# Reordering of the query/key norm, gate and score steps in the mixer's interleaved schedule

A Trainium2 kernel in raw Bass, reviewed for correctness before it was run.

## The reference

~~~python
import math
import jax
import jax.numpy as jnp
from jax import lax
import numpy as np
D_MODEL = 1024
BATCH = 1
SEQ = 256
DEPTH = 2
DEC_BATCH = 8
DEC_SEQ = 8
PAST_LEN = 2048
PAGE_SIZE = 128
N_META = 16
GDN_HEADS = 4
GDN_DK = 128
GDN_DV = 128
GDN_QK_W = GDN_HEADS * GDN_DK
GDN_V_W = GDN_HEADS * GDN_DV
GDN_CONV = 4
GDN_CONV_CH = 2 * GDN_QK_W + GDN_V_W
CHUNK = 64
SC_CH = D_MODEL - GDN_V_W
SC_CONV = 3
D_FF = 2816
NORM_EPS = 1e-6
L2_EPS = 1e-6
OFF_Q = 0
OFF_K = OFF_Q + GDN_QK_W
OFF_V = OFF_K + GDN_QK_W
OFF_Z = OFF_V + GDN_V_W
OFF_BETA = OFF_Z + GDN_V_W
OFF_A = OFF_BETA + GDN_HEADS
OFF_B = OFF_A + GDN_HEADS
OFF_C = OFF_B + SC_CH
OFF_H = OFF_C + SC_CH
PROJ_W = OFF_H + SC_CH
kernel_name = "hymba_gdn_shortconv_macaron_step"
def rms_norm(x, gain):
    xf = x.astype(jnp.float32)
    y = xf * lax.rsqrt(jnp.mean(xf * xf, axis=-1, keepdims=True) + NORM_EPS)
    return (y * gain.astype(jnp.float32)).astype(x.dtype)
def l2_normalize(x):
    return x * lax.rsqrt(jnp.sum(x * x, axis=-1, keepdims=True) + L2_EPS)
def causal_dw_conv(x_ext, w):
    width = w.shape[0]
    t = x_ext.shape[1] - width + 1
    out = x_ext[:, 0:t] * w[0]
    for i in range(1, width):
        out = out + x_ext[:, i:i + t] * w[i]
    return out
def swiglu(x, w_gate, w_up, w_down):
    return (jax.nn.silu(x @ w_gate) * (x @ w_up)) @ w_down
def gdn_chunks(q, k, v, beta, g, s0, chunk):
    bsz, t, h, _ = q.shape
    n = t // chunk
    def blocks(a):
        return jnp.moveaxis(a.reshape((bsz, n, chunk) + a.shape[2:]), 3, 1)
    qb, kb, vb, bb, gb = blocks(q), blocks(k), blocks(v), blocks(beta), blocks(g)
    G = jnp.cumsum(gb, axis=-1)
    idx = jnp.arange(chunk)
    strict = idx[:, None] > idx[None, :]
    incl = idx[:, None] >= idx[None, :]
    diff = G[..., :, None] - G[..., None, :]
    d_strict = jnp.exp(jnp.where(strict, diff, -jnp.inf))
    d_incl = jnp.exp(jnp.where(incl, diff, -jnp.inf))
    kk = jnp.einsum('bhnid,bhnjd->bhnij', kb, kb)
    tmat = bb[..., :, None] * kk * d_strict + jnp.eye(chunk, dtype=jnp.float32)
    u = lax.linalg.triangular_solve(tmat, bb[..., None] * vb, left_side=True, lower=True)
    w = lax.linalg.triangular_solve(tmat, (bb * jnp.exp(G))[..., None] * kb, left_side=True, lower=True)
    qk = jnp.einsum('bhnid,bhnjd->bhnij', qb, kb) * d_incl
    q_dec = qb * jnp.exp(G)[..., None]
    k_tail = kb * jnp.exp(G[..., -1:] - G)[..., None]
    e_last = jnp.exp(G[..., -1])
    xs = tuple(jnp.moveaxis(a, 2, 0) for a in (q_dec, k_tail, u, w, qk, e_last))
    def step(s, inp):
        qd, kt, uc, wc, qkc, el = inp
        nv = uc - jnp.einsum('bhlk,bhkv->bhlv', wc, s)
        o = jnp.einsum('bhlk,bhkv->bhlv', qd, s) + jnp.einsum('bhij,bhjv->bhiv', qkc, nv)
        s = el[..., None, None] * s + jnp.einsum('bhlk,bhlv->bhkv', kt, nv)
        return s, o
    s, o = lax.scan(step, s0, xs)
    o = jnp.transpose(o, (1, 0, 3, 2, 4)).reshape(bsz, t, h, o.shape[-1])
    return o, s
def mixer(h, conv_gdn_buf, sconv_buf, s0, segments, w_in, w_out, conv_gdn, conv_sc, a_log, dt_bias, gdn_norm):
    bsz, t, _ = h.shape
    f32 = jnp.float32
    proj = h @ w_in
    qkv = proj[..., OFF_Q:OFF_Z]
    z = proj[..., OFF_Z:OFF_BETA]
    b_raw = proj[..., OFF_BETA:OFF_A]
    a_raw = proj[..., OFF_A:OFF_B]
    gate_b = proj[..., OFF_B:OFF_C]
    gate_c = proj[..., OFF_C:OFF_H]
    h_in = proj[..., OFF_H:PROJ_W]
    qkv_ext = jnp.concatenate([conv_gdn_buf.astype(qkv.dtype), qkv], axis=1)
    new_conv_gdn = qkv_ext[:, qkv_ext.shape[1] - (GDN_CONV - 1):]
    qkv = jax.nn.silu(causal_dw_conv(qkv_ext, conv_gdn)).astype(f32)
    q = l2_normalize(qkv[..., :GDN_QK_W].reshape(bsz, t, GDN_HEADS, GDN_DK)) * (GDN_DK ** -0.5)
    k = l2_normalize(qkv[..., GDN_QK_W:2 * GDN_QK_W].reshape(bsz, t, GDN_HEADS, GDN_DK))
    v = qkv[..., 2 * GDN_QK_W:].reshape(bsz, t, GDN_HEADS, GDN_DV)
    beta = jax.nn.sigmoid(b_raw.astype(f32))
    g = -jnp.exp(a_log.astype(f32)) * jax.nn.softplus(a_raw.astype(f32) + dt_bias.astype(f32))
    s = s0.astype(f32)
    outs = []
    start = 0
    for length, chunk in segments:
        sl = slice(start, start + length)
        o_seg, s = gdn_chunks(q[:, sl], k[:, sl], v[:, sl], beta[:, sl], g[:, sl], s, chunk)
        outs.append(o_seg)
        start += length
    o = jnp.concatenate(outs, axis=1) if len(outs) > 1 else outs[0]
    o = o * lax.rsqrt(jnp.mean(o * o, axis=-1, keepdims=True) + NORM_EPS) * gdn_norm.astype(f32)
    o = o * jax.nn.silu(z.astype(f32).reshape(bsz, t, GDN_HEADS, GDN_DV))
    o = o.reshape(bsz, t, GDN_V_W).astype(h.dtype)
    u = gate_c * h_in
    u_ext = jnp.concatenate([sconv_buf.astype(u.dtype), u], axis=1)
    new_sconv = u_ext[:, u_ext.shape[1] - (SC_CONV - 1):]
    y_sc = gate_b * causal_dw_conv(u_ext, conv_sc)
    out = jnp.concatenate([o, y_sc], axis=-1) @ w_out
    return out, s, new_conv_gdn, new_sconv
def trunk(x, state_gdn, cache_gdn_conv, cache_sconv, segments, w_in, w_out, conv_gdn, conv_sc,
          a_log, dt_bias, gdn_norm, norm_gains, ffn1_gate, ffn1_up, ffn1_down, ffn2_gate, ffn2_up, ffn2_down):
    states, convs, sconvs = [], [], []
    for l in range(DEPTH):
        ng = norm_gains[l]
        x = x + 0.5 * rms_norm(swiglu(rms_norm(x, ng[0]), ffn1_gate[l], ffn1_up[l], ffn1_down[l]), ng[1])
        mix, s, cg, cs = mixer(rms_norm(x, ng[2]), cache_gdn_conv[l], cache_sconv[l], state_gdn[l], segments,
                               w_in[l], w_out[l], conv_gdn[l], conv_sc[l], a_log[l], dt_bias[l], gdn_norm[l])
        x = x + rms_norm(mix, ng[3])
        x = x + 0.5 * rms_norm(swiglu(rms_norm(x, ng[4]), ffn2_gate[l], ffn2_up[l], ffn2_down[l]), ng[5])
        states.append(s)
        convs.append(cg)
        sconvs.append(cs)
    return x, jnp.stack(states), jnp.stack(convs), jnp.stack(sconvs)
def setup_inputs(seed: int = 0) -> dict:
    key = jax.random.key(seed)
    ks = jax.random.split(key, 20)
    nrm = jax.random.normal
    dt = jnp.exp(jax.random.uniform(ks[9], (DEPTH, GDN_HEADS), minval=math.log(1e-3), maxval=math.log(1e-1)))
    return {
        "x_prompt": nrm(ks[0], (BATCH, SEQ, D_MODEL), jnp.float32),
        "x_sample": nrm(ks[1], (DEC_BATCH, DEC_SEQ, D_MODEL), jnp.float32),
        "state_gdn": 0.1 * nrm(ks[2], (DEPTH, DEC_BATCH, GDN_HEADS, GDN_DK, GDN_DV), jnp.float32),
        "cache_gdn_conv": nrm(ks[3], (DEPTH, DEC_BATCH, GDN_CONV - 1, GDN_CONV_CH), jnp.float32),
        "cache_sconv": nrm(ks[4], (DEPTH, DEC_BATCH, SC_CONV - 1, SC_CH), jnp.float32),
        "meta_tokens": nrm(ks[5], (N_META, D_MODEL), jnp.float32),
        "w_in": nrm(ks[6], (DEPTH, D_MODEL, PROJ_W), jnp.float32) * D_MODEL ** -0.5,
        "w_out": nrm(ks[7], (DEPTH, D_MODEL, D_MODEL), jnp.float32) * D_MODEL ** -0.5,
        "conv_gdn": nrm(ks[8], (DEPTH, GDN_CONV, GDN_CONV_CH), jnp.float32) * GDN_CONV ** -0.5,
        "conv_sc": nrm(ks[10], (DEPTH, SC_CONV, SC_CH), jnp.float32) * SC_CONV ** -0.5,
        "a_log": jnp.log(jax.random.uniform(ks[11], (DEPTH, GDN_HEADS), minval=1.0, maxval=16.0)),
        "dt_bias": dt + jnp.log(-jnp.expm1(-dt)),
        "gdn_norm": 1.0 + 0.01 * nrm(ks[12], (DEPTH, GDN_DV), jnp.float32),
        "norm_gains": 1.0 + 0.01 * nrm(ks[13], (DEPTH, 6, D_MODEL), jnp.float32),
        "ffn1_gate": nrm(ks[14], (DEPTH, D_MODEL, D_FF), jnp.float32) * D_MODEL ** -0.5,
        "ffn1_up": nrm(ks[15], (DEPTH, D_MODEL, D_FF), jnp.float32) * D_MODEL ** -0.5,
        "ffn1_down": nrm(ks[16], (DEPTH, D_FF, D_MODEL), jnp.float32) * D_FF ** -0.5,
        "ffn2_gate": nrm(ks[17], (DEPTH, D_MODEL, D_FF), jnp.float32) * D_MODEL ** -0.5,
        "ffn2_up": nrm(ks[18], (DEPTH, D_MODEL, D_FF), jnp.float32) * D_MODEL ** -0.5,
        "ffn2_down": nrm(ks[19], (DEPTH, D_FF, D_MODEL), jnp.float32) * D_FF ** -0.5,
    }
def reference(x_prompt, x_sample, state_gdn, cache_gdn_conv, cache_sconv, meta_tokens, w_in, w_out,
              conv_gdn, conv_sc, a_log, dt_bias, gdn_norm, norm_gains, ffn1_gate, ffn1_up, ffn1_down,
              ffn2_gate, ffn2_up, ffn2_down):
    weights = (w_in, w_out, conv_gdn, conv_sc, a_log, dt_bias, gdn_norm, norm_gains,
               ffn1_gate, ffn1_up, ffn1_down, ffn2_gate, ffn2_up, ffn2_down)
    bsz, seq, _ = x_prompt.shape
    meta = jnp.broadcast_to(meta_tokens.astype(x_prompt.dtype)[None], (bsz, N_META, D_MODEL))
    xp = jnp.concatenate([meta, x_prompt], axis=1)
    zero_state = jnp.zeros((DEPTH, bsz, GDN_HEADS, GDN_DK, GDN_DV), jnp.float32)
    zero_conv = jnp.zeros((DEPTH, bsz, GDN_CONV - 1, GDN_CONV_CH), x_prompt.dtype)
    zero_sconv = jnp.zeros((DEPTH, bsz, SC_CONV - 1, SC_CH), x_prompt.dtype)
    yp, state_p, conv_p, sconv_p = trunk(xp, zero_state, zero_conv, zero_sconv,
                                         ((N_META, N_META), (seq, CHUNK)), *weights)
    dec_seq = x_sample.shape[1]
    ys, state_s, conv_s, sconv_s = trunk(x_sample, state_gdn, cache_gdn_conv, cache_sconv,
                                         ((dec_seq, dec_seq),), *weights)
    y_prompt = yp[:, N_META:]
    return (y_prompt, ys, state_p.astype(state_gdn.dtype), conv_p, sconv_p,
            state_s.astype(state_gdn.dtype), conv_s, sconv_s)
_drawn_inputs = setup_inputs
def setup_inputs(seed=0):
    import zlib
    import numpy as np
    out = dict(_drawn_inputs(seed))
    spreads = {}
    factors = {}
    for name, (base, spread) in spreads.items():
        noise = np.random.default_rng([zlib.crc32(name.encode()), seed]).standard_normal(out[name].shape)
        drawn = base * np.exp(spread * noise) if base else spread * noise
        out[name] = jnp.asarray(drawn.astype(out[name].dtype))
    for name, factor in factors.items():
        out[name] = (out[name] * factor).astype(out[name].dtype)
    return out
~~~

## The kernel before

This version passed the check below.

Parts that the change does not touch are left out, as marked.

~~~python
import itertools
from contextlib import ExitStack
import numpy as np
import concourse.bass as bass
from concourse import mybir
F32 = mybir.dt.float32
F32R = mybir.dt.float32r
ALU = mybir.AluOpType
ACT = mybir.ActivationFunctionType
P = 128
DEPTH = 2
D_MODEL = 1024
KT = D_MODEL // P
HEADS = 4
N_PROMPT, N_META = 256, 16
SEQS, SEQ_T = 8, 8
N_SAMPLE = SEQS * SEQ_T
T = N_PROMPT + N_SAMPLE + N_META
TT = 3
TP = TT * P
C_TILE = 2
META_AT = N_SAMPLE
D_FF = 2816
FT = D_FF // P
DH = FT // 2
QKV_T = 12
GW, SW = 4, 3
EPS = 1e-6
BARRED = -1e4
G_HIST, S_HIST = GW - 1, SW - 1
G_SEQ0, S_SEQ0 = G_HIST + N_META + N_PROMPT, S_HIST + N_META + N_PROMPT
G_STEP, S_STEP = G_HIST + SEQ_T, S_HIST + SEQ_T
G_LEN, S_LEN = G_SEQ0 + SEQS * G_STEP, S_SEQ0 + SEQS * S_STEP
N_UP, N_DOWN, N_IN, N_OUT = FT, 2 * KT, 14, 4
A_LEN, D_LEN = 2 * KT * P, DH * P
AT_UP = (0, N_UP + N_DOWN + N_IN + N_OUT)
AT_DOWN = (N_UP, N_UP + N_DOWN + N_IN + N_OUT + N_UP)
AT_IN = N_UP + N_DOWN
AT_OUT = AT_IN + N_IN
CHUNKS = 2 * (N_UP + N_DOWN) + N_IN + N_OUT
FIRST_CHUNK = (AT_UP[0], AT_IN, AT_UP[1])
LAST_CHUNK = (AT_IN - 1, AT_UP[1] - 1, CHUNKS - 1)
LAST_BUT_ONE = (LAST_CHUNK[0] - 1, LAST_CHUNK[2] - 1)
SLOTS = 3
OUT_BANK = [2, 0, 1, 3]
PR_UP = (0, N_UP + N_DOWN + 2 * N_IN + 2 * N_OUT)
PR_DOWN = (N_UP, PR_UP[1] + N_UP)
PR_IN = N_UP + N_DOWN
PR_OUT = PR_IN + 2 * N_IN
PRODUCTS = 2 * (N_UP + N_DOWN) + 2 * N_IN + 2 * N_OUT
C_GAIN, C_CG, C_CS, C_GN = 0, 48, 96, 108
N_PAR = 109
MASKS = ["ident", "ones", "incl_full", "incl_seq", "same_seq", "bar_full", "bar_seq"]
SMALL_MASKS = ["pair", "ident", "lv2", "lv4", "lv8", "lv8_meta", "lv16"]
LEVELS = {0: [2, 4, 8, 16, 32, 64], 1: [2, 4, 8, 16, 32, 64], 2: [2, 4, 8]}
ORDER = [2, 0, 1]
PARTS = 3
PART_KT = [(0, 3), (3, 6), (6, KT)]
SQUARE = 32
QUAD = 32
READS = 2 * HEADS
TILES = [("qkv", n) for n in range(6)] + [("z", 0), ("qkv", 6), ("qkv", 7), ("z", 1), ("qkv", 8), ("z", 2), ("qkv", 9), ("z", 3),
                                         ("qkv", 10), ("qkv", 11)] + [("b", n) for n in range(4)]
for n in range(4):
    TILES += [("c", n), ("h", n)]
TILE_OF = {tile: i for i, tile in enumerate(TILES)}
HALVED = {c for c in range(CHUNKS) if not any(at <= c < at + N_DOWN for at in AT_DOWN)}
PIECE = list(itertools.accumulate([2 if c in HALVED else 1 for c in range(CHUNKS)], initial=0))
def end_of_chunk(c):
    if c < AT_IN:
        return c
    if c < AT_UP[1]:
        return PR_IN + 2 * (c - AT_IN) + 1
    return PR_UP[1] + c - AT_UP[1]
def chunk_length(c):
    return D_LEN if any(at <= c < at + N_DOWN for at in AT_DOWN) else A_LEN
FIRST_TILE = 4
HEAD = [
    ("entry",), ("gate_rows",), ("hi", 1, 0), ("evac", 0), ("tap", 0), ("hi", 1, 1), ("gate_read",), ("lo", 1, 0), ("gate_cols",),
    ("evac", 1), ("conv", 0),
]
BEHIND_PART = [
    [],
    [("evac", 2), ("evac", 3)],
    [],
    [("silu", 0), ("tap", 1), ("sq", 0), ("evac", 4), ("hi", 2, 0)],
    [],
    [("conv", 1), ("tap", 2)],
    [("gate_g",), ("silu", 1), ("tap", 3)],
    [("sq", 1), ("conv", 2), ("lo", 1, 1), ("conv", 3), ("silu", 2), ("hi", 2, 1), ("tap", 4), ("sq", 2), ("hi", 3, 0),
     ("lo", 2, 0), ("conv", 4), ("hi", 3, 1), ("evac", 5)],
    [("silu", 3), ("tap", 5), ("silu", 4), ("cum",), ("lo", 2, 1), ("sq", 3), ("evac", 6)],
    [("conv", 5)],
    [("qk_sum", 0), ("silu", 5)],
    [("qk_col", 0)],
    [("evac", 7), ("gb", 2), ("lo", 3, 0), ("tap", 7)],
    [("gb", 0)],
    [],
    [("lo", 3, 1)],
    [("sq", 4), ("evac", 8), ("hi", 4, 0), ("gb", 1)],
    [],
    [("tap", 8), ("sq", 5), ("conv", 7), ("lo", 4, 0), ("table",)],
    [("conv", 8), ("silu", 6), ("hi", 4, 1)],
    [],
    [("evac", 9), ("silu", 7), ("silu", 8), ("evac", 10), ("sq", 6), ("sq", 7), ("qk_sum", 1), ("qk", 2)],
    [("qk_col", 1), ("norms",), ("kk", 2), ("unit", 2), ("qk", 0), ("kk", 0), ("lo", 4, 1)],
    [("nt", 2), ("qk", 1), ("unit", 0), ("hi", 5, 0)],
    [],
    [("hi", 5, 1)],
    [("nt", 0), ("x", 2, 2), ("kk", 1), ("evac", 11)],
    [("lo", 5, 0), ("tap", 10)],
    [("evac", 12), ("unit", 1)],
    [("read", 0), ("x", 0, 2), ("y", 2, 2), ("silu", 9)],
    [("lo", 5, 1), ("mirror", 2, 2), ("read", 1), ("conv", 10), ("nt", 1), ("x", 2, 4)],
    [("silu", 10), ("y", 0, 2), ("y", 2, 4), ("hi", 6, 0), ("tap", 12), ("x", 1, 2)],
    [("hi", 6, 1), ("mirror", 0, 2), ("lo", 6, 0), ("x", 0, 4), ("y", 1, 2), ("y", 0, 4), ("hi", 7, 0), ("mirror", 1, 2)],
    [("x", 1, 4), ("mirror", 0, 4), ("x", 0, 8), ("conv", 12), ("read", 2), ("evac", 13)],
    [("silu", 11), ("y", 1, 4), ("mirror", 2, 4), ("silu", 12), ("evac", 14), ("x", 2, 8), ("y", 0, 8)],
    [("y", 2, 8), ("mirror", 2, 8), ("x", 0, 16), ("hi", 7, 1), ("lo", 6, 1), ("kt", 2), ("lo", 7, 0), ("mirror", 0, 8), ("hi", 8, 0),
     ("mirror", 1, 4)],
    [("tap", 14), ("hi", 8, 1), ("evac", 15)],
    [("y", 0, 16), ("conv", 14), ("x", 1, 8)],
    [("silu", 13), ("silu", 14), ("tap", 15)],
    [("read", 3), ("read", 4), ("key_hi", 0), ("x", 0, 32), ("conv", 15), ("evac", 16)],
    [("lo", 7, 1)],
    [("read", 5), ("silu", 15), ("key_norms",), ("mirror", 0, 16), ("place", 0), ("key_lo", 0)],
    [],
    [("read", 6), ("key_twin", 0), ("y", 0, 32), ("y", 1, 8), ("mirror", 1, 8), ("lo", 8, 0), ("lo", 8, 1), ("vt", 2)],
    [("read", 7), ("hi", 9, 0)],
    [("kst",), ("hi", 9, 1), ("key_hi", 1), ("x", 0, 64), ("x", 1, 16), ("evac", 17)],
    [("y", 1, 16), ("nv", 2)],
    [("val_hi", 0), ("kt", 0)],
    [("st", 2), ("key_lo", 1), ("evac", 18), ("oC",), ("mirror", 1, 16), ("o", 2), ("x", 1, 32), ("hi", 10, 0), ("lo", 9, 0),
     ("val_lo", 0)],
    [("hi", 10, 1), ("val_twin", 0), ("lo", 9, 1)],
    [("yt", 0, 64), ("spread", 0, 0), ("vt", 0), ("spread", 1, 0), ("tap", 17), ("place", 1)],
    [("vt", 1), ("y", 1, 32), ("sn", 0, 0), ("key_twin", 1), ("evac", 19)],
    [("ks", 0), ("x", 1, 64), ("o_cols", 2), ("val_hi", 1), ("sn", 1, 0), ("nv", 0), ("spread", 2, 0)],
    [("conv", 17), ("o_inv", 2), ("val_lo", 1), ("lo", 10, 0), ("evac", 20), ("val_twin", 1), ("spread", 3, 0), ("o", 0),
     ("yt", 1, 64), ("st", 0), ("evac", 21), ("conv", 19)],
    [("sn", 2, 0), ("o_cols", 0), ("sn", 3, 0), ("rob", 2), ("spread", 0, 1), ("ks", 1), ("tap", 19), ("hi", 11, 0), ("tap", 21),
     ("o_inv", 0)],
    [],
    [],
    [("lo", 10, 1)],
    [("conv", 21), ("kt", 1), ("spread", 1, 1), ("sn", 0, 1), ("hi", 11, 1), ("evac", 22)],
    [("nv", 1), ("sn", 1, 1), ("o_low", 2), ("lo", 11, 0), ("o", 1), ("spread", 2, 1), ("lo", 11, 1), ("spread", 3, 1)],
    [("rob", 0), ("o_cols", 1), ("hi", 12, 0)],
    [("evac", 23), ("tap", 23), ("sn", 2, 1)],
    [],
    [("o_inv", 1), ("hi", 12, 1), ("lo", 12, 0), ("rob", 1)],
    [("hi", 13, 0), ("lo", 12, 1)],
    [],
    [("evac", 24), ("conv", 23), ("hi", 13, 1), ("o_low", 0), ("evac", 25)],
    [("sn", 3, 1)],
    [("o_low", 1), ("tap", 25), ("st", 1), ("evac", 26)],
    [],
    [("lo", 13, 0)],
    [("evac", 27), ("conv", 25), ("finish",), ("out_o", 0), ("out_o", 1), ("out_o", 2), ("out", 0), ("out", 1), ("out_o", 3),
     ("out", 2), ("out", 3), ("out", 4), ("out", 5), ("out", 6), ("out", 7)],
]
def mixer_steps():
    steps = list(HEAD)
    for now, work in enumerate(BEHIND_PART):
        steps.append(("part", FIRST_TILE + now // PARTS, now % PARTS))
        steps += work
    return steps
EVACUATED_BY = {
    "gate_rows": "dve", "qk_sum": "act", "qk_col": "dve", "cum": "act", "gb": "act", "qk": "dve", "kk": "dve", "vt": "act", "x": "dve", "y": "dve",
    "yt": "dve", "kt": "act", "kst": "dve", "nv": "dve", "ks": "dve", "o": "act", "st": "dve", "rob": "dve",
    "sn": "dve",
}
def delta_groups():
    order, left_psum, n = [], {}, {"dve": 0, "act": 0}
    for step in mixer_steps():
        if step[0] in EVACUATED_BY and step != ("o", C_TILE):
            order.append(step)
            engine = EVACUATED_BY[step[0]]
            left_psum[step] = (engine, n[engine])
            n[engine] += 1
    return order, left_psum, n
class Signal:
    def __init__(self, sem, per_layer=0, by=1):
        self.sem, self.per, self.by = sem, per_layer, by
    def at(self, n, layer=0):
        return (layer * self.per + n + 1) * self.by
class Chain:
    def __init__(self, engine, sem):
        self.engine, self.sem, self.n = engine, sem, 0
    def step(self, ins):
        ins.then_inc(self.sem, 1)
        self.n += 1
        self.engine.wait_ge(self.sem, self.n)
def decoder_trunk(nc, io):
    ctx = ExitStack()
    with ctx:
        cursor = [(nc.sbuf_base + 63) // 64 * 64]
        def place(name, shape, dt, at):
            return nc.alloc_sbuf_tensor_at(name, shape, dt, offset=at)
        def region(nbytes):
            at = cursor[0]
            cursor[0] = (at + nbytes + 31) // 32 * 32
            return at
        def size(shape):
            return int(np.prod(shape[1:])) * 4
        def sb(name, shape, dt=F32):
            return place(name, shape, dt, region(size(shape)))
        def stack(at, *specs):
            out = []
            for name, shape, dt in specs:
                out.append(place(name, shape, dt, at))
                at += (size(shape) + 31) // 32 * 32
            return out, at
        X = sb("X", [P, KT, T])
        XH = sb("XH", [P, KT, TP], F32R)
        XL = sb("XL", [P, KT, TP], F32R)
        raw_at = [region(A_LEN * 4) for i in range(SLOTS)]
        RAW = [place(f"RAW{i}", [P, A_LEN], F32, raw_at[i]) for i in range(SLOTS)]
        WL = [place(f"WL{i}", [P, A_LEN], F32R, raw_at[i]) for i in range(SLOTS)]
        WH = [sb(f"WH{i}", [P, A_LEN], F32R) for i in range(SLOTS)]
        W8R = sb("W8R", [P, KT * 8])
        W8X = sb("W8X", [P, KT, 4 * HEADS], F32R)
        SEQ_S = sb("SEQ_S", [P, SEQS, HEADS, P])
        PR_S = sb("PR_S", [P, HEADS, P])
        PAR_ALL = sb("PAR_ALL", [P, DEPTH, N_PAR])
        HALF_G = sb("HALF_G", [P, DEPTH, 2, KT])
        EPSC = sb("EPSC", [P, 2])
        HIST_G = sb("HIST_G", [P, DEPTH, QKV_T, SEQS, G_HIST])
        HIST_S = sb("HIST_S", [P, DEPTH, 4, SEQS, S_HIST])
        GATE_P = sb("GATE_P", [P, DEPTH, 2, HEADS])
        MK = sb("MK", [P, len(MASKS), P])
        SMK = sb("SMK", [P, len(SMALL_MASKS), SQUARE])
        IND = sb("IND", [P, SEQS + 1])
        IND4 = sb("IND4", [P, SEQS // 2])
        RB = sb("RB", [P, T])
        sq_at = region(3 * TP * 4)
        (SQX0, SQX1, ACCY), sq_end = stack(sq_at, ("SQX0", [P, TP], F32), ("SQX1", [P, TP], F32), ("ACCY", [P, TP], F32))
        (XM0, XM1), xm_end = stack(sq_at, ("XM0", [P, HEADS, P], F32), ("XM1", [P, HEADS, P], F32))
        assert xm_end <= sq_end - (TP - T) * 4
        SQY = [sb(f"SQY{i}", [P, TP]) for i in range(2)]
        SQUARES = [SQX0, SQX1, *SQY]
        ACCX = sb("ACCX", [P, TP])
        TMP = [sb(f"TMP{i}", [P, T]) for i in range(2)]
        RC = sb("RC", [P, 4, TT])
        NEW_G = sb("NEW_G", [P, QKV_T, 1 + SEQS, G_HIST])
        NEW_S = sb("NEW_S", [P, 4, 1 + SEQS, S_HIST])
        TOK = sb("TOK", [P, 16, TT, HEADS])
        B8 = sb("B8", [P, TT, 2 * HEADS])
        NEG_A = sb("NEG_A", [P, DEPTH, HEADS])
        SEQ_EL = sb("SEQ_EL", [P, HEADS, SEQS + 1])
        SEQ_GB = sb("SEQ_GB", [P, HEADS, SEQS + 1])
        SSQ = sb("SSQ", [P, TT, 2 * HEADS])
        SUMS = sb("SUMS", [P, TP])
        h_at = region(2 * FT * T * 4)
        (HH, HL), h_end = stack(h_at, ("HH", [P, FT, T], F32R), ("HL", [P, FT, T], F32R))
        (KTL, MI, _), e_end = stack(h_at, ("KTL", [P, TT, HEADS, P], F32), ("MI", [P, C_TILE, HEADS, P], F32),
                                    ("VSPARE", [P, HEADS, P], F32))
        (EXT,), at = stack(e_end - size([P, 2 * HEADS, G_LEN]), ("EXT", [P, QKV_T, G_LEN], F32))
        (OH, _, OL), _ = stack(at, ("OH", [P, HEADS, TP], F32R), ("OV", [P, HEADS, TP], F32),
                                  ("OL", [P, HEADS, TP], F32R))
        (QKV, UEXT, ZS, BY, QKM), at = stack(
            at, ("QKV", [P, QKV_T, TP], F32), ("UEXT", [P, 4, S_LEN], F32), ("ZS", [P, HEADS, T], F32),
            ("BY", [P, 4, T], F32), ("QKM", [P, TT, HEADS, P], F32))
        assert at <= h_end, (at - h_at, h_end - h_at)
        per_tile = size([P, HEADS, P])
        NB, MB, N64 = [], [], []
        for t in range(TT):
            home = h_at + (TT + C_TILE if t == C_TILE else t) * per_tile
            (nb, mb, n64), _ = stack(home, (f"NB{t}", [P, HEADS, SQUARE], F32), (f"MB{t}", [P, HEADS, SQUARE], F32),
                                     (f"N64_{t}", [2 * SQUARE, HEADS, 2 * SQUARE], F32))
            NB.append(nb)
            MB.append(mb)
            N64.append(n64)
        SB0 = place("SB0", [P, HEADS, P], F32R, at - (TT - C_TILE) * per_tile)
        SB1 = place("SB1", [P, HEADS, P], F32R, sq_at)
        VSP0 = place("VSP0", [P, HEADS, P], F32R, h_at + (TT + C_TILE) * per_tile)
        SQ8 = place("SQ8", [P, KT, T], F32, at - size([P, KT, T]))
        g_at = region(8 * T * 4)
        (GR0, GR1, UR0, UR1, SG0, SG1, HF0, HF1), g_end = stack(
            g_at, *[(f"{n}{i}", [P, T], F32) for n in ("GR", "UR", "SG", "HF") for i in range(2)])
        GR, UR, SG, HF = [GR0, GR1], [UR0, UR1], [SG0, SG1], [HF0, HF1]
        (VS, CV0, CV1, RB2), at = stack(g_at, ("VS", [P, TT, HEADS, P], F32), ("CV0", [P, G_LEN], F32),
                                   ("CV1", [P, G_LEN], F32), ("RB2", [P, T], F32))
        (CV2, CV3), cv_end = stack(g_at, ("CV2", [P, G_LEN], F32), ("CV3", [P, G_LEN], F32))
        CV = [CV0, CV1, CV2, CV3]
        assert cv_end <= g_at + size([P, TT, HEADS, P])
        assert at <= g_end
        y_at = region(KT * T * 4)
        (Y,), y_end = stack(y_at, ("Y", [P, KT, T], F32))
        (DA, EGB, KST), at = stack(y_at, ("DA", [P, TT, HEADS, P], F32), ("EGB", [P, HEADS, P], F32),
                                   ("KST", [P, HEADS, P], F32))
        KSP0 = place("KSP0", [P, HEADS, P], F32R, at - 2 * per_tile)
        KSP1 = place("KSP1", [P, HEADS, P], F32R, at - per_tile)
        VSP1 = place("VSP1", [P, HEADS, P], F32R, g_at + C_TILE * per_tile)
        KSP, VSP = [KSP0, KSP1], [VSP0, VSP1]
        assert at <= y_end
        assert cursor[0] <= nc.sbuf_usable_end, (cursor[0], nc.sbuf_usable_end)
        XB = {0: XM0[:, :, :], 1: XM1[:, :, :], 2: EGB[:, :, :]}
        NVP = DA
        PS = ctx.enter_context(nc.psum_tensor("PS", [P, 8, 512], F32))
        GROUP_ORDER, LEFT_PSUM, N_EVAC = delta_groups()
        GROUP_INDEX = {name: n for n, name in enumerate(GROUP_ORDER)}
        def sig(name, per, by=1):
            return Signal(ctx.enter_context(nc.semaphore(name)), per, by)
        def sem(name):
            return ctx.enter_context(nc.semaphore(name))
# ... lines 307 to 379 left out
        GATE_ROWS = PS[0:4 * HEADS, 5 + GROUP_INDEX["gate_rows",] % 3, 0:T]
        P16 = PS[:, 4, 0:48].rearrange("p (t c) -> p t c", t=TT)
        CUM = PS[:, 5 + GROUP_INDEX["cum",] % 3, :]
        GCOL = CUM[:, 24:36].rearrange("p (t h) -> p t h", t=TT)
        GLAST = CUM[:, 36:48].rearrange("p (t h) -> p t h", t=TT)
        SEQ_GL = CUM[:, 48:84].rearrange("p (h s) -> p h s", h=HEADS)
        O_COLS = PS[:, 4, 72:84].rearrange("p (t h) -> p t h", t=TT)
        Y_COLS, X_COLS = PS[:, 7, 400:400 + TT], PS[:, 6, 400:400 + TT]
        Y_ROWS, X_ROWS = PS[:, 7, 0:TP], PS[:, 6, 0:TP]
# ... lines 389 to 408 left out
        STEPS = mixer_steps()
        SEQ_G = SEQ_GB[:, :, :]
        SEQ_READ = PS[:, 3, :].rearrange("p (h n) -> p h n", h=HEADS)
        READ_QK = PS[:, 3, :].rearrange("p (h two n) -> p h two n", h=HEADS, two=2)
        NTH = {step: sum(other[0] == step[0] for other in STEPS[:n]) for n, step in enumerate(STEPS)}
        SEQ_NAMES = [name for name in GROUP_ORDER if name[0] == "sn"]
        SEQ_BUF = [SB0, SB1]
        def quad(n):
            return slice(n * QUAD, (n + 1) * QUAD)
        KEY_HI, KEY_LO = [(0, 1), (0, 1)], [(2, 3), (2, 3)]
        VAL_HI, VAL_LO = [(0, 2), (1, 3)], [(1, 3), (0, 2)]
        SILUS = [TILES[step[1]] for step in STEPS if step[0] == "silu"]
# ... lines 421 to 569 left out
        def _(act):
# ... lines 571 to 650 left out
            def tap0_of(layer, i):
# ... lines 652 to 666 left out
                act.activation(CV[n % 2][:, 0:S_LEN - 2], UEXT[:, n, 0:S_LEN - 2], ACT.Copy,
                               scale=PAR_ALL[:, layer, C_CS + n:C_CS + n + 1]).then_inc(tap0.sem, 1)
            def silu(layer, i):
                kind, n = TILES[i]
                if kind == "z":
# ... lines 672 to 690 left out
            def mixer(layer):
                act.preload_act_table(ACT.Exp)
                for step in STEPS:
                    what, t = step[0], step[-1]
                    if what == "tap":
                        tap0_of(layer, t)
                    elif what == "silu":
                        silu(layer, t)
                    elif what == "hi":
                        split_high(*ahead(layer, AT_IN + step[1], 2), step[2])
                    elif what == "sq":
                        act.wait_ge(act_out.sem, silu_of("qkv", t, layer))
                        if t >= HEADS:
                            act.wait_ge(filled.sem, filled.at(GROUP_INDEX["qk_sum", 0], layer))
                        act.activation(SQUARES[t % HEADS][:, 0:T], QKV[:, t, 0:T], ACT.Square).then_inc(qk_sq.sem, 1)
                    elif what == "qk_sum":
                        group(step, layer)
                        evacuated(act.activation(SUMS[:, 0:T], row_bank(step), ACT.Copy))
# ... lines 709 to 840 left out
        def _(dve):
# ... lines 842 to 1009 left out
            def mixer(layer):
                for step in STEPS:
# ... lines 1012 to 1014 left out
                    elif what == "conv":
                        convolve(layer, t)
                    elif what == "lo":
                        split_low(*ahead(layer, AT_IN + step[1], 2), step[2])
                    elif what == "gate_read":
# ... lines 1020 to 1042 left out
                    elif what == "cum":
                        dve.wait_ge(filled.sem, filled.at(GROUP_INDEX[step], layer))
                        ch.step(dve.tensor_copy(GC, GCOL))
                        dve.tensor_tensor(T2, GLAST, GC, ALU.subtract).then_inc(to_act.sem, 1)
                    elif what == "norms":
                        ch.step(dve.tensor_tensor(RB2[:, :], RB[:, :], RB[:, :], ALU.mult))
                        act_group(("cum",), layer)
                        ch.step(dve.tensor_scalar(NEG_EG, EG, -1.0, None, ALU.mult))
                        own(("qk_col", 0), layer)
                        own(("qk_col", 1), layer)
                        dve.reciprocal(T0, SSQ[:, :, HEADS:]).then_inc(to_act.sem, 1)
                        dve.wait_ge(to_act.sem, to_act.at(2, layer))
                        dve.tensor_tensor(CK, T0, BETA, ALU.mult)
                        ch.step(dve.tensor_scalar(WQ, SSQ[:, :, 0:HEADS], EPS * P, None, ALU.mult))
                    elif what == "qk_col":
                        sums = group(step, layer)[:, 0:TT, 0:P:SQUARE]
                        evacuated(dve.tensor_scalar(SSQ[:, :, t * HEADS:(t + 1) * HEADS], sums, EPS, None, ALU.add))
                    elif what == "gb":
# ... lines 1061 to 1064 left out
                        ins.then_inc(dd_raw.sem, 1)
                    elif what == "qk":
                        group(step, layer)
                        act_group(("gb", t), layer)
# ... lines 1069 to 1071 left out
                        evacuated(dve.tensor_tensor(QKM[:, t, :, :], group(step, layer), DA[:, t, :, :], ALU.mult))
                    elif what == "kk":
                        own(("qk", t), layer)
                        kk = group(step, layer)
                        for h in range(HEADS):
                            ins = dve.scalar_tensor_tensor(DA[:, t, h, :], kk[:, h, :], CK[:, t, h:h + 1], DA[:, t, h, :],
                                                           ALU.mult, ALU.mult)
                        evacuated(ins)
                    elif what == "unit":
                        if NTH[step] == 0:
                            dve.wait_ge(qk_hist.sem, qk_hist.at(0, layer))
                        own(("kk", t), layer)
                        for b in range(P // SQUARE):
                            pairs = small_mask("pair")[block(b), :].unsqueeze(1).to_broadcast([SQUARE, HEADS, SQUARE])
# ... lines 1086 to 1089 left out
                    elif what == "nt":
                        dve.wait_ge(pair_set.sem, pair_set.at(NTH["unit", t], layer))
                        dve.transpose(flat(NB[t][:, :, :]), flat(MB[t][:, :, :])).then_inc(turned.sem, 1)
                    elif what == "mirror":
# ... lines 1094 to 1248 left out
        def _(pe):
# ... lines 1250 to 1399 left out
            def mixer(layer):
# ... lines 1401 to 1404 left out
                for step in STEPS:
# ... lines 1406 to 1408 left out
                    elif what == "part":
# ... lines 1410 to 1419 left out
                        if end == KT:
                            ins.then_inc(products.sem, 1)
                    elif what == "qk_sum":
                        pe.wait_ge(qk_sq.sem, qk_sq.at((t + 1) * HEADS - 1, layer))
                        bank_free(step, layer)
                        for h in range(HEADS):
                            ins = pe.matmul(row_bank(step)[block(h)], mask("ones", SQUARE), SQUARES[h][:, 0:T], start=True, stop=True)
                        ins.then_inc(filled.sem, 1)
                    elif what == "qk_col":
                        evacuated(("qk_sum", t), layer)
                        bank_free(step, layer)
                        for q in range(TT):
# ... lines 1432 to 1462 left out
                    elif what == "gb":
                        pe.wait_ge(to_act.sem, to_act.at(1, layer))
                        per_head_products(step, layer, lambda h: GC[:, t, h:h + 1].to_broadcast([P, P]), None, transpose=True)
                    elif what == "qk":
                        pe.wait_ge(act_out.sem, silu_of("qkv", 2 * HEADS - 1, layer))
                        per_head_products(step, layer, lambda h: kT(tcols(t))[:, h, :], lambda h: qT(tcols(t))[:, h, :])
                    elif what == "kk":
                        per_head_products(step, layer, lambda h: kT(tcols(t))[:, h, :], lambda h: kT(tcols(t))[:, h, :])
                    elif what == "vt":
# ... lines 1472 to 1536 left out
                    elif what == "oC":
                        t = C_TILE
                        pe.wait_ge(seq_keys.sem, seq_keys.at(0, layer))
                        evacuated(("nv", t), layer)
                        evacuated(("qk", t), layer)
                        for h in range(HEADS):
                            pe.matmul(SEQ_READ[:, h, 0:N_SAMPLE], NVP[:, t, h, :], QKM[:, t, h, 0:N_SAMPLE],
# ... lines 1544 to 1572 left out
                    elif what == "o" and t != C_TILE:
                        evacuated(("nv", t), layer)
                        pe.wait_ge(q_decayed.sem, q_decayed.at(ORDER.index(t), layer))
                        evacuated(("qk", t), layer)
                        bank_free(step, layer)
                        out = heads_bank(step)
# ... lines 1579 to 1667 left out
def layout(a):
    L = DEPTH
# ... lines 1670 to 1700 left out
OUTS = {
# ... lines 1702 to 1704 left out
def kernel(**inputs):
# ... lines 1706 to 1709 left out
    for name, a in layout({k: np.asarray(v) for k, v in inputs.items()}).items():
        arrays[f"in_{name}"] = np.ascontiguousarray(a)
        io[name] = nc.dram_tensor(f"in_{name}", a.shape, F32, kind="ExternalInput").ap()
    for name, shape in OUTS.items():
        io[name] = nc.dram_tensor(f"out_{name}", shape, F32, kind="ExternalOutput").ap()
# ... lines 1715 to 1724 left out
~~~

## The change

The change moves steps within `BEHIND_PART` so that the gate broadcasts `gb` 2 and `gb` 0 run before the first query/key norm sum, with `qk_sum` 0 and `qk_col` 0 placed a few parts later. Near the end of the query/key tiles, the squares, the last key SiLU and two score products are rearranged so that `qk` 2 and `qk` 0 are issued before `qk_sum` 1. Group indices, PSUM banks and evacuation counts are all derived from the step list, so they follow the new order. The aim is to shorten engine waits without changing the arithmetic.

~~~diff
--- before.py
+++ after.py
@@ -90,21 +90,21 @@
     [("sq", 1), ("conv", 2), ("lo", 1, 1), ("conv", 3), ("silu", 2), ("hi", 2, 1), ("tap", 4), ("sq", 2), ("hi", 3, 0),
      ("lo", 2, 0), ("conv", 4), ("hi", 3, 1), ("evac", 5)],
     [("silu", 3), ("tap", 5), ("silu", 4), ("cum",), ("lo", 2, 1), ("sq", 3), ("evac", 6)],
     [("conv", 5)],
-    [("qk_sum", 0), ("silu", 5)],
-    [("qk_col", 0)],
+    [("silu", 5)],
+    [],
     [("evac", 7), ("gb", 2), ("lo", 3, 0), ("tap", 7)],
     [("gb", 0)],
-    [],
-    [("lo", 3, 1)],
+    [("qk_sum", 0)],
+    [("qk_col", 0), ("lo", 3, 1)],
     [("sq", 4), ("evac", 8), ("hi", 4, 0), ("gb", 1)],
     [],
     [("tap", 8), ("sq", 5), ("conv", 7), ("lo", 4, 0), ("table",)],
     [("conv", 8), ("silu", 6), ("hi", 4, 1)],
     [],
-    [("evac", 9), ("silu", 7), ("silu", 8), ("evac", 10), ("sq", 6), ("sq", 7), ("qk_sum", 1), ("qk", 2)],
-    [("qk_col", 1), ("norms",), ("kk", 2), ("unit", 2), ("qk", 0), ("kk", 0), ("lo", 4, 1)],
+    [("evac", 9), ("silu", 7), ("evac", 10), ("sq", 6), ("sq", 7), ("silu", 8), ("qk", 2), ("qk", 0), ("qk_sum", 1)],
+    [("qk_col", 1), ("norms",), ("kk", 2), ("unit", 2), ("kk", 0), ("lo", 4, 1)],
     [("nt", 2), ("qk", 1), ("unit", 0), ("hi", 5, 0)],
     [],
     [("hi", 5, 1)],
     [("nt", 0), ("x", 2, 2), ("kk", 1), ("evac", 11)],
~~~

## The check

The check is the build for the chip, then a run in the instruction-level simulator with its race detector on. The run must end, and the outputs must be finite and agree with the reference within bounds. The ways it can end:

A. it passes
B. a data race: two accesses to the same memory (SBUF, PSUM or DRAM) that nothing orders, a PSUM bank conflict among them
C. a semaphore race: a wait that different increments can meet, or an increment or clear that is not ordered with a wait and can change what the wait sees
D. deadlock or hang: instructions wait on each other for ever, whether the build finds the cycle, the simulator stops, or the run times out
E. NaN or inf turns up in an output or on the way
F. wrong values: finite, but they differ from the reference by more than the check allows
G. a read of memory that was never written or still holds another tile's data, or an access out of bounds
H. the build refuses the kernel: no space, an operand or instruction that the hardware rules do not allow, or a check of the builder such as low-precision accumulation
I. the chip stops the program with an error

## The review, before the run

The diff edits only the step table, and the gpsimd, scalar, vector and tensor programs walk `STEPS` in that order. Two questions follow: does each rotating bank still get freed, and does every wait still have its producer at an earlier or independent place?

**Bank rotation.** Bank is `5 + GROUP_INDEX % 3`. The new order gives:
- gate_rows 0 (bank 5), cum 1 (bank 6), gb2 2 (bank 7), gb0 3 (bank 5)
- qk_sum0 4 (bank 6), qk_col0 5 (bank 7), gb1 6 (bank 5)
- qk2 7 (bank 6), qk0 8 (bank 7), qk_sum1 9 (bank 5), qk_col1 10 (bank 6)
- kk2 11 (bank 7), kk0 12 (bank 5)

`LEFT_PSUM` is recomputed from the same list, so evacuation counts match engine order.

**CUM in bank 6.** DVE also reads `GCOL` and `GLAST` there, and ACT is the counted evacuator. The next user of the bank used to be `gb` 2, which waits for `to_act.at(1)`; it is now `qk_sum` 0. PE has passed that same wait in `gb` 2 and `gb` 0 first, and PE issues in order. Safe.

**SUMS.** `qk_sum` 1 overwrites it on ACT after the group is filled. PE runs `qk_col` 0, the reader of the first contents, before `qk_sum` 1. Safe.

**SQUARES, second use.** `sq` 4 waits for `filled.at(GROUP_INDEX["qk_sum", 0])`. `qk_sum` 0 sits two parts before `sq` 4 in the new table, so PE and ACT both reach it first. Safe.

**DA and the early `qk` 0.** It needs `gb` 0, which is much earlier, and does not need `CK`. `kk` 0 still follows `norms` and `qk` 0. `norms` still follows both `qk_col` steps. Safe.

**Squares against SiLUs on ACT: the least trusted place.** The new list has `("silu", 7), ("evac", 10), ("sq", 6), ("sq", 7), ("silu", 8), ("qk", 2)`. The two step kinds number different things. `silu` takes an index into `TILES` (`kind, n = TILES[i]`), while `sq` takes a qkv channel tile (`QKV[:, t, 0:T]`).

`TILES` starts with qkv 0–5 at 0–5, then `("z", 0)` at 6, `("qkv", 6)` at 7 and `("qkv", 7)` at 8. So `sq` 6 needs `silu` 7, which precedes it. `sq` 7 needs `silu` 8, which now comes after it.

The square begins with `act.wait_ge(act_out.sem, silu_of("qkv", t, layer))`, here for qkv 7. `SILUS` is built from the step order, where `silu` 8 is the ninth SiLU (0, 1, 2, 3, 4, 5, 6, 7, 8). Only eight have been issued when ACT reaches `sq` 7. Both steps sit in the same ACT loop: `silu(layer, t)` is called from ACT's own `mixer`. ACT therefore waits on an increment that stands behind the wait in its own stream. The shown code offers no other source for that SiLU.

The old list had `silu` 8 before `sq` 6 and `sq` 7, so the wait was already covered.

The stall spreads in layer 0. PE reaches `qk` 2 and waits for `silu_of("qkv", 2 * HEADS - 1, layer)`, the same SiLU. DVE waits for the `qk` 2 group to be filled. Nothing downstream can release ACT.

The body of `silu_of` is not shown. If it returned a smaller count, `sq` 7 would square unwritten `QKV` and the fault would be a race or a read of unwritten data. The baseline relies on it as the data dependency for both the squares and `qk`, so a real wait on that SiLU is by far the likelier reading.

**Numerics, shapes and space.** No operand, allocation or dtype changes.

Chances: A 3%, B 2%, C 1%, D 91%, E 0.5%, F 1%, G 1%, H 0.5%, I 0%.

Forecast: D

## The result

The version deadlocked.

~~~text
DeadlockException: Deadlock detected!
simulate(): machine quiescent with 11 timeline(s) still parked — deadlock:
  core 0 I-1291: parked on SemWait { wait: SyncWait { sync_type: semaphore, id: 160, ant_name: Some("act_out"), wait_mode: sem_ge_imm, wait_value: Some(9), wait_reg: None }, receive_overhead_ns: 4 }
  core 0 I-287: parked on SemWait { wait: SyncWait { sync_type: semaphore, id: 130, ant_name: Some("products"), wait_mode: sem_ge_imm, wait_value: Some(50), wait_reg: None }, receive_overhead_ns: 0 }
  core 0 I-3322: parked on SemWait { wait: SyncWait { sync_type: semaphore, id: 186, ant_name: Some("filled"), wait_mode: sem_ge_imm, wait_value: Some(8), wait_reg: None }, receive_overhead_ns: 11 }
  core 0 I-744: parked on SemWait { wait: SyncWait { sync_type: semaphore, id: 157, ant_name: Some("proj_read"), wait_mode: sem_ge_imm, wait_value: Some(13), wait_reg: None }, receive_overhead_ns: 35 }
  core 0 I-745: parked on DeviceAcquire { device: Engine { engine: Pool, component: WAIT_STAGE }, role: OTHER, parts: DeviceParts { mask: 65535, mode: 0 } }
  core 0 I-747: parked on DeviceAcquire { device: Engine { engine: Pool, component: WAIT_STAGE }, role: OTHER, parts: DeviceParts { mask: 65535, mode: 0 } }
  core 0 I-748: parked on DeviceAcquire { device: Engine { engine: Pool, component: WAIT_STAGE }, role: OTHER, parts: DeviceParts { mask: 65535, mode: 0 } }
  core 0 I-750: parked on DeviceAcquire { device: Engine { engine: Pool, component: WAIT_STAGE }, role: OTHER, parts: DeviceParts { mask: 65535, mode: 0 } }
  core 0 I-751: parked on DeviceAcquire { device: Engine { engine: Pool, component: WAIT_STAGE }, role: OTHER, parts: DeviceParts { mask: 65535, mode: 0 } }
  core 0 I-753: parked on DeviceAcquire { device: Engine { engine: Pool, component: WAIT_STAGE }, role: OTHER, parts: DeviceParts { mask: 65535, mode: 0 } }
  core 0 I-7872: parked on SemWait { wait: SyncWait { sync_type: semaphore, id: 160, ant_name: Some("act_out"), wait_mode: sem_ge_imm, wait_value: Some(9), wait_reg: None }, receive_overhead_ns: 12 }
  Core 0: ACT waits for an instruction of its own.
  Core 0: ACT is stuck at I-1291 (EventSemaphore, just before kernel.py:705): act_out (Sem160) is 8 and must be >= 9. ACT I-1296 (Activation, kernel.py:679) would add 1, but comes 4 instructions after this wait, on the same engine; 23 more instructions would add to it.
[cut]
~~~

## The repair

A later version passed the same check. Against the failing version:

~~~diff
--- before.py
+++ after.py
@@ -96,19 +96,19 @@
     [("evac", 7), ("gb", 2), ("lo", 3, 0), ("tap", 7)],
     [("gb", 0)],
     [("qk_sum", 0)],
     [("qk_col", 0), ("lo", 3, 1)],
     [("sq", 4), ("evac", 8), ("hi", 4, 0), ("gb", 1)],
     [],
     [("tap", 8), ("sq", 5), ("conv", 7), ("lo", 4, 0), ("table",)],
     [("conv", 8), ("silu", 6), ("hi", 4, 1)],
     [],
-    [("evac", 9), ("silu", 7), ("evac", 10), ("sq", 6), ("sq", 7), ("silu", 8), ("qk", 2), ("qk", 0), ("qk_sum", 1)],
+    [("evac", 9), ("silu", 7), ("silu", 8), ("evac", 10), ("sq", 6), ("sq", 7), ("qk", 2), ("qk", 0), ("qk_sum", 1)],
     [("qk_col", 1), ("norms",), ("kk", 2), ("unit", 2), ("kk", 0), ("lo", 4, 1)],
     [("nt", 2), ("qk", 1), ("unit", 0), ("hi", 5, 0)],
     [],
     [("hi", 5, 1)],
     [("nt", 0), ("x", 2, 2), ("kk", 1), ("evac", 11)],
     [("lo", 5, 0), ("tap", 10)],
     [("evac", 12), ("unit", 1)],
     [("read", 0), ("x", 0, 2), ("y", 2, 2), ("silu", 9)],
     [("lo", 5, 1), ("mirror", 2, 2), ("read", 1), ("conv", 10), ("nt", 1), ("x", 2, 4)],
~~~

## Why

The fault is one line of `BEHIND_PART`: `("silu", 7), ("evac", 10), ("sq", 6), ("sq", 7), ("silu", 8), ("qk", 2)`. It puts a square before the SiLU that produces its input, and both run on ACT.

The two step kinds use different numbers. `silu` indexes `TILES` (`kind, n = TILES[i]`), while `sq` names a qkv tile (`QKV[:, t, 0:T]`). Since `("z", 0)` stands at index 6 of `TILES`, `("qkv", 6)` is index 7 and `("qkv", 7)` is index 8. So `sq` 6 needs `silu` 7, and `sq` 7 needs `silu` 8.

Each square starts with `act.wait_ge(act_out.sem, silu_of("qkv", t, layer))`. The step table issues SiLUs in the order 0 to 8, so `("qkv", 7)` is the ninth entry of `SILUS`. With `Signal.at` and an increment of 1, that is a wait for 9 in layer 0. Eight SiLUs stand before `sq` 7, so the semaphore stops at 8.

The message agrees: `act_out (Sem160) is 8 and must be >= 9`. Counting lines from `def mixer(layer):` on ACT puts line 705 at the `ACT.Square` activation. Line 679 falls in the left-out lines that begin inside `silu`.

The message's totals also fit. There are 16 `silu` steps per layer and two layers, so 32 increments less 8 leaves 24. The tool names one and counts `23 more instructions`.

In code order, the waiter I-1291 (`sq` 7) comes first and the holder I-1296 (`silu` 8) comes later, on the same engine. ACT waits for its own later instruction, so it never reaches it. No other engine has to take part.

Three of the other parked waits fit this:

- I-7872 also waits for `act_out` at 9. That is the value of PE's wait in `qk`, `silu_of("qkv", 2 * HEADS - 1, layer)`. The wait is correct in itself; its producer is stuck.
- I-3322 waits for `filled` at 8. `qk` 2 has group index 7, and `at(7)` is 8, so this fits DVE waiting for the product that PE has not issued.
- I-287 waits for `products` at 50. `PR_IN` is 38, so 50 means tile 11. PE stops at `qk` 2 behind part 0 of tile 11, and the count rises only after that tile's last part.

The engines of I-7872, I-3322 and I-287 are not printed, so these matches rest on the values.

The repair changes that one line. It puts `("silu", 8)` back directly behind `("silu", 7)`, before both squares. The wait for 9 then stands after all nine increments in ACT's stream. This is a cure: the wait is untouched, and the square really does read what that SiLU writes. Lowering the wait would have let `sq` 7 read `QKV` too early.

The rest of the change has nothing to do with the fault. The later `qk_sum` 0 and `qk_col` 0, and `qk` 2 and `qk` 0 ahead of `qk_sum` 1, all remain in the version that passed.

The repair also moves `("evac", 10)` behind `silu` 8. Whether leaving it between the two SiLUs would pass is not run. The body of `silu_of` is not shown, but the value 9 supports the reading above. The producer behind I-744's `proj_read` wait is not settled by the evidence.

## On a chip

The same program would be expected to hang on a chip, ending in an execution timeout; this is not run. It rests on the code, where the wait and its only timely increment sit on one engine in the wrong order, and on the Trainium skill's PSUM page, which says ScalarE's queue is strict FIFO, so the SiLU cannot overtake the wait.

## The review in hindsight

The review was right in cause and letter. The step that decided it was translating the two numberings through `TILES`: `sq` 7 works on qkv tile 7, which is `silu` 8, and the new line puts that SiLU behind the square.

It then counted the SiLUs issued before `sq` 7, eight against a ninth needed, and checked that both steps run in ACT's own loop. The run shows exactly 8 against 9.

Its group count put `qk` 2 at index 7, which matches the parked wait for `filled` at 8. It also foresaw that PE would park at `qk` 2 on the same SiLU, as I-7872's wait value suggests. It cleared the moved `qk_sum`, `qk_col` and `qk` steps, and the repair keeps all of those moves.

It named the body of `silu_of` as something it could not read, and said what a smaller count would mean. No real flaw shows.

## What to carry to other kernels

When a change reorders a step table that several engines walk, list each engine's steps in the new order and check that every wait on a semaphore that the same engine increments stands after the increments it needs from that engine. Translate step numbers through their tables first: here `silu` 8 and `sq` 7 named the same qkv tile. A wait that needs an increment standing behind it on the same in-order engine cannot be released, and the engines that depend on its work then park as well.
